# A change to a kernel

A Trainium2 kernel in Tile. Each change is traced through the code before it is run; then its result is given, and at the end why.

## The inputs

From the reference program:

~~~python
D_MODEL = 1024
BATCH = 1
SEQ = 512
DEPTH = 2
GRID_W = 64
CTX_LEN = 256
N_AB = (DEPTH + 1) // 2
N_C = DEPTH // 2
A_HEADS = 8
A_KV_HEADS = 2
A_HEAD_DIM = 64
A_WIDTH = A_HEADS * A_HEAD_DIM
A_KV_WIDTH = A_KV_HEADS * A_HEAD_DIM
WINDOW = 128
Q_BLOCK = WINDOW
ROPE_BASE = 10000.0
B_WIDTH = D_MODEL // 2
CONV_W = 3
AB_IN_WIDTH = 2 * A_WIDTH + 2 * A_KV_WIDTH + 4 * B_WIDTH
AB_OUT_WIDTH = A_WIDTH + B_WIDTH
C_HEADS = 8
C_KEY_DIM = 128
C_VAL_DIM = D_MODEL // C_HEADS
C_F_WIDTH = C_HEADS * C_KEY_DIM
C_I_WIDTH = C_HEADS * C_VAL_DIM
C_IN_WIDTH = 3 * C_F_WIDTH + 2 * C_I_WIDTH
CHUNK = 32
DEEPNORM_ALPHA = (2 * DEPTH) ** 0.25
DEEPNORM_BETA = (8 * DEPTH) ** -0.25
LN_EPS = 1e-5
RMS_EPS = 1e-6
HEAD_DIM = 64
N_ATTN_HEADS = 8
N_KV_GROUPS = 2
GQA_RATIO = N_ATTN_HEADS // N_KV_GROUPS
ATTN_WIDTH = N_ATTN_HEADS * HEAD_DIM
N_MLP_GROUPS = 8
MLP_WIDTH = N_MLP_GROUPS * HEAD_DIM
MIX_WIDTH = ATTN_WIDTH + MLP_WIDTH
KV_WIDTH = N_KV_GROUPS * HEAD_DIM
N_BRANCH = 3
def setup_inputs(seed=0):
    out = dict(first_inputs(seed))
    for name, value in second_inputs(seed + 1).items():
        if name != "x":
            out[name + "_2"] = value
    return out
def setup_inputs(seed=0):
    import zlib
    import numpy as np
    out = dict(_drawn_inputs(seed))
    spreads = {}
    factors = {'ctx': 4.593,
     'sink_ab': 64.0,
     'gnorm_c': 8.0,
     'cmp_b1_2': 3.194,
     'gmlp_ln_g_2': 4.847,
     'gmlp_ln_b_2': 24.143,
     'conv_b_2': 2.672,
     'ple_norm_g_2': 7.341,
     'cmp_b2_2': 2.941}
    for name, (base, spread) in spreads.items():
        noise = np.random.default_rng([zlib.crc32(name.encode()), seed]).standard_normal(out[name].shape)
        drawn = base * np.exp(spread * noise) if base else spread * noise
        out[name] = __import__('jax').numpy.asarray(drawn.astype(out[name].dtype))
    for name, factor in factors.items():
        out[name] = (out[name] * factor).astype(out[name].dtype)
    return out
~~~

## The kernel

This version passes the check below. Parts that the changes do not touch are left out, as marked.

~~~python
import math
from contextlib import ExitStack
import numpy as np
import concourse.bass as bass
import concourse.tile as tile
from concourse import mybir
from concourse._compat import with_exitstack
F32 = mybir.dt.float32
F32R = mybir.dt.float32r
BF16 = mybir.dt.bfloat16
U8 = mybir.dt.uint8
AF = mybir.ActivationFunctionType
# ... lines 13 to 80 left out
def _pack(a):
# ... lines 82 to 100 left out
    for j in range(4):
        for b in (2304, 1280, 1792, 2816):
            cols.append(b + 128 * j + ar(128))
# ... lines 104 to 108 left out
    for h in range(8):
        for b in (1024, 2048, 0, 4096):
            cols.append(b + 128 * h + ar(128))
# ... lines 112 to 141 left out
    c.append(np.stack([_cols(a["c"][0]), _cols(a["c_ctx"])], 2).reshape(128, 16))
# ... lines 143 to 148 left out
    c.append(sk)
# ... lines 150 to 157 left out
class _Slots:
    def __init__(self, fill=()):
        self.fill, self.sides, self.debt = iter(fill), [], 0.0
    def side(self, steps):
        if next(steps, self) is not self:
            self.sides.append(steps)
# ... lines 164 to 169 left out
class _K:
    BANKS = {"mm": 2, "s": 3, "pt": 2, "o": 1}
# ... lines 172 to 181 left out
    def bk(self, tag, shape, name=None):
        return self.ps.tile(shape, F32, name=name or tag, tag=tag, bufs=self.BANKS[tag])
    def big(self, shape=(128, 512)):
        self.nbig += 1
        return self.bk(("mm", "mm", "s", "s", "s")[self.nbig % 5], list(shape), "bg")
# ... lines 187 to 213 left out
    def mm3(self, ps, w, x, k0=0, nk=8, first=True, last=True, c=128):
        for _ in self.mm3_steps(ps, w, x, range(k0, k0 + nk), first, last, c, k0):
# ... lines 216 to 293 left out
    def ada(self, b, tmp, tag="ada_sb", bufs=2):
# ... lines 295 to 306 left out
        pt = self.bk("pt", [128, 2, 128], "adat")
        for i in range(2):
            nc.tensor.transpose(pt[:, i, :], sb[:, 128 * i:128 * i + 128], self.ident)
        sums = tmp.tile([128, 2, 2], F32, name="ada_s", tag="ada_s", bufs=2)
        nc.vector.tensor_reduce(sums, pt.rearrange("p i (g j) -> p i j g", g=4)[:, :, 0:2, :], axis=AX.X, op=ALU.add)
# ... lines 312 to 319 left out
        to = self.h[:, 0:2, :].rearrange("p a b -> p (a b)")
# ... lines 321 to 344 left out
    def layer_norm(self, r, l, tmp, done):
        for _ in self.layer_norm_steps(r, l, tmp, done):
            pass
    def layer_norm_steps(self, r, l, tmp, done, total=None, bank="o", tag="nq"):
        nc = self.nc
        W = 256
# ... lines 351 to 355 left out
        mu = self.bk(bank, [128, W], "mu")
# ... lines 357 to 365 left out
        rs = self.rstd(sq, W, self.mean1k, LN_EPS / ALPHA ** 2, tmp, bank)
# ... lines 367 to 371 left out
    def sumsq(self, piece, W, tmp, tag="nq", fold=None):
        s = []
        for i in range(4):
            s.append(tmp.tile([128, 2, W], F32, name="nq", tag=tag, bufs=4))
# ... lines 376 to 384 left out
    def ab(self, sx, sc):
# ... lines 386 to 388 left out
        with ExitStack() as s1, ExitStack() as s2:
# ... lines 390 to 396 left out
            with ExitStack() as s3:
                dense = self.ab_dense(s3, hx, hc, qst, qc, kst, vt, sga, ob)
                next(dense)
                late = self.pool(s3, "ab_l")
                with self.tc.manual_schedule(engines={mybir.EngineType.PE}):
                    self.ab_units(late, qst, qc, kst, vt, sga, _Slots(dense))
# ... lines 403 to 418 left out
            latents = self.project8_steps(d["wo_ab"], self.operand(cx), [slice(0, S)], out, banks=["pt", "mm", "s", "s", "mm", "s", "s", "s"])
# ... lines 420 to 423 left out
            for _ in latents:
# ... lines 425 to 431 left out
    def ab_units(self, at, qst, qc, kst, vt, sga, slot):
        blocks = [(qc, n, S, []) for n in range(2)]
        for n in range(4):
            blocks.append((qst, n, 0, [(n + e, {-1: 1, 0: None, 1: 0}[e]) for e in (-1, 0, 1) if 0 <= n + e < 4]))
        units = [(blk, rp) for blk in blocks for rp in range(2)]
        last = None
        for unit in units + [None]:
# ... lines 439 to 444 left out
            if last:
                (_, n0, t0_, lb0), rp0, P = last
                keys = [4, 5] + [b for b, _ in lb0]
# ... lines 448 to 468 left out
    def turned(self, at, P, kk):
        nc = self.nc
        out = []
        for kb in kk:
            pt = self.bk("pt", [128, 512])
            for g in range(2):
                for i in range(2):
                    c = (2 * g + i) * 128
                    nc.tensor.transpose(pt[:, c:c + 128], P[g][:, i, kb * 128:(kb + 1) * 128], self.ident)
            out.append(at.tile([128, 512], F32, name="ptS", tag="ptS", bufs=3))
            self.nc.scalar.copy(out[-1], pt)
# ... lines 480 to 491 left out
    def ab_dense(self, st, hx, hc, qst, qc, kst, vt, sga, ob):
# ... lines 493 to 497 left out
        pss = [self.big() for _ in range(3)]
        psc = [self.big((128, 256)) for _ in range(2)] + [self.bk("pt", [128, 256])]
# ... lines 500 to 525 left out
        def proj(m):
            if m < 3:
                return ((pss[m], slice(0, S)), (psc[m], slice(S, T)))
            if m >= 9:
                for b in [b for _, b in zip(range(1), more)]:
                    self.ada_rest(b, at)
            if m < 6:
                w = self.wsplit(d["w_ab"][m])
                p, pc = self.big(), self.bk("pt", [128, 256])
            else:
                w = next(wq)
                p, pc = self.bk("mm", [128, S]), self.bk("mm", [128, 256])
# ... lines 538 to 560 left out
        for a, b in ((0, 4), (4, 6)):
            pv = self.bk("pt", [128, 4, 128])
# ... lines 563 to 602 left out
    def ab_unit(self, at, q, kst, rp, lb):
        nc = self.nc
        nb = len(lb)
        W = 256 + 128 * nb
        nr = 3 if nb else 2
        P = []
        for g in range(2):
# ... lines 610 to 617 left out
            if nb:
                parts.append((1, 256, lb[0][0] * 128, 128 * nb, [(i, m) for i, (_, m) in enumerate(lb) if m is not None],
# ... lines 620 to 651 left out
            P.append(p_)
# ... lines 653 to 655 left out
    def project8(self, *args):
        for _ in self.project8_steps(*args):
            pass
    def project8_steps(self, src, x, passes, evac, after=None, banks=None):
        for pi, sl in enumerate(passes):
# ... lines 661 to 676 left out
    def c_ctx(self, hc, norm):
        nc, d = self.nc, self.d
        xc = [lambda k, t=t: t[:, k, :] for t in hc]
        with ExitStack() as s2:
# ... lines 681 to 687 left out
            for h in range(8):
                pst = self.bk("s", [128, 2, 128])
                for dr in range(2):
                    next(steps, None)
                    next(steps, None)
                    p = self.bk("mm", [128, L])
# ... lines 694 to 708 left out
                    pt = self.bk("pt", [128, 2, 128])
                    for t in range(2):
                        nc.tensor.transpose(pt[:, t, :], kk[:, 128 * t:128 * t + 128], self.ident)
                    ks = tp.tile([128, 2, 128], F32, name="ks", tag="ks", bufs=3)
                    nc.scalar.copy(ks, pt)
# ... lines 714 to 717 left out
    def token_major(self, src, nn, xf, ts, bank, evac):
        nc = self.nc
        for n in range(nn):
            pss = [bank() for _ in ts]
# ... lines 722 to 731 left out
    def c_main(self, hx):
# ... lines 733 to 735 left out
        with ExitStack() as s2:
# ... lines 737 to 744 left out
            def proj(m):
                p = self.bk("mm", [128, S])
                self.mm3(p, self.wsplit(d["w_c"][m]), xx)
                return p
            for _ in self.head_in(0, tp, proj):
# ... lines 750 to 760 left out
    def head_in(self, h, tp, proj):
# ... lines 762 to 782 left out
        self.heads.append([KK, QQ, ff, kd, q])
        yield
    def head_gate(self, h, tp, proj):
# ... lines 786 to 789 left out
        self.heads[0].append(g)
# ... lines 791 to 827 left out
    def head_out(self, h, tp, iv):
# ... lines 829 to 833 left out
        for dr in range(2):
            pt = self.bk("pt", [128, 4, 128])
            for c in range(4):
                nc.tensor.transpose(pt[:, c, :], KK[:, dr, 128 * c:128 * c + 128], self.ident)
            kts.append(tp.tile([128, 4, 128], F32, name="kt", tag="kt", bufs=2))
            nc.scalar.copy(kts[dr], pt)
            nc.gpsimd.tensor_copy(st_[dr][:, 3 * dr, :], self.sctx[:, dr, h, :])
        for dr in range(2):
            order = [0, 1, 2, 3] if dr == 0 else [3, 2, 1, 0]
            pk = self.bk("pt", [128, 4, 128])
# ... lines 844 to 860 left out
        pt = self.bk("pt", [128, 4, 128])
        for c in range(4):
            nc.tensor.transpose(pt[:, c, :], on[:, c, :], self.ident)
        nc.vector.tensor_mul(self.oy[:, h, :], pt.rearrange("p a b -> p (a b)"), g)
    def c_out(self, cp):
# ... lines 866 to 868 left out
        for sl in HALVES:
# ... lines 870 to 872 left out
        kw = [[self.te.tile([128, 1024], F32R, name="kw", tag=t, bufs=b) for _ in range(2)]
              for t, b in (("kqc", 3), ("kq", 2), ("ff", 2))]
        for hf, sl in enumerate(HALVES):
            bank = ("o", "pt")[hf]
            total = cp.tile([128, 256], F32, name="total", tag="total", bufs=2)
            order = range(8)
            if hf:
                order = [*kept, *(m for m in range(8) if m not in kept)]
            for i, m in enumerate(order):
                w = (kept.pop(m) if m in kept else self.wsplit(self.d["wo_c"][m])) if hf or not 3 <= m < 6 else None
# ... lines 883 to 896 left out
            steps = self.layer_norm_steps(r, 1, cp, lambda k, xn: None, [total], bank, "lq")
# ... lines 898 to 902 left out
            self.norm_out(nrm, "pre_mix", 0, sl, sq, bank)
    def norm_in(self, *args):
        now(self.norm_in_steps(*args))
    def norm_in_steps(self, tmp, gain, l, sl):
# ... lines 907 to 909 left out
        for _ in range(4):
# ... lines 911 to 913 left out
    def norm_out(self, tmp, gain, l, sl, sq, bank="o", dst=None):
        pr = self.rstd(sq, sl.stop - sl.start, self.mean1k, NORM_EPS, tmp, bank)
        self.normed(tmp, pr, lambda k: self.h[:, k, sl], lambda k: self.c(gain, 8 * l + k), range(8), sl, dst)
    def scaled_in(self, gain, l, sl, dst=None, ks=range(8)):
# ... lines 918 to 929 left out
    def normed(self, tmp, pr, src, g, ks, sl, dst=None):
# ... lines 931 to 967 left out
    def group(self, srcs, banks, more=None, slot=None):
        pss = [self.bk(b, [128, S]) for _, b in zip(srcs, banks)]
        wq = self.wqueue([*srcs, *srcs])
        for sl in HALVES:
            x = [lambda k, t=t: t[:, k, sl] for t in self.a]
            for p in pss:
                for k, _ in enumerate(self.mm3_steps(p[:, sl], next(wq), x)):
# ... lines 975 to 979 left out
    def mixer(self, l, at):
# ... lines 981 to 995 left out
        with ExitStack() as sl_, ExitStack() as sg:
# ... lines 997 to 1016 left out
            if True:
                for hf in self.nsa(lp, qst, kst, kcst, vv, vcz, gt, cmask, slot):
                    slot.side(self.mix_norm(l, "attn_g", self.ao, 0, hf, True, 4 if hf else 2))
# ... lines 1020 to 1038 left out
                self.up = self.group([wu[i] for i in range(self.GROUP)], ("mm", "mm", "s", "s", "s", "pt", "pt"), slot=slot)
                assert not slot.sides
# ... lines 1041 to 1043 left out
    def mix_norm(self, l, gain, src, k0, hf, quick=False, wait=2):
        nc, tmp = self.nc, self.nrm
        sq = [tmp.tile([128, 2, 256], F32, name="msq", tag="nq", bufs=4) for _ in range(2)]
# ... lines 1047 to 1050 left out
        for _ in range(wait):
            yield
        pr = yield from self.rstd_steps([sq[0][:, 0, :]], 256, self.mean512, NORM_EPS * (1 if quick else 4), tmp, "pt")
        g = lambda k: self.c(gain, 4 * l + k - k0)
        if quick:
            return self.normed(tmp, pr, lambda k: src[:, k - k0, :], g, range(k0, k0 + 4), HALVES[hf])
        pr_ = tmp.tile([128, 256], F32, name="pr", tag="nt", bufs=4)
        nc.scalar.copy(pr_, pr)
        for k in range(k0, k0 + 4):
            t = tmp.tile([128, 256], F32, name="nt", tag="nt", bufs=4)
            nc.gpsimd.tensor_mul(t, src[:, k - k0, :], pr_)
            hi, lo = (x[:, k, HALVES[hf]] for x in self.a)
# ... lines 1063 to 1065 left out
    def mixer_in(self, l, at, gp, u, qst, kst, kcst, vv, vcz, gt):
# ... lines 1067 to 1071 left out
        ptt = lambda n, s: self.bk("pt", s, n)
# ... lines 1073 to 1095 left out
        with self.tc.issue_after(self.hold) if l else ExitStack():
            nc.vector.tensor_mul(ws, ws, tri[:, None, :].to_broadcast([128, 8, 128]))
        v = gp.tile([128, 4, S], F32, name="v")
        def proj(m, bank=self.big):
            p = bank()
# ... lines 1101 to 1127 left out
        zv = lambda ts, bank: self.token_major(d[f"w_zv{l}"], 1, lambda k, b, t: self.a[b][:, k, 128 * t:128 * t + 128], ts,
                                               bank, gln_evac)
        zv((0, 1), lambda: self.bk("mm", [128, 512]))
# ... lines 1131 to 1133 left out
        pg = self.bk("pt", [128, S])[0:24, :]
        gr = dict(zip(order, self.group([wi[m] for m in order], ("s", "s", "s", "mm", "mm"), (pg, wgs))))
# ... lines 1136 to 1171 left out
        def spatial(i, hf):
            p = self.bk("mm", [128, 2, 2, 128])
            for j in range(2):
                for c in range(2):
                    for e in range(2):
                        g = 4 * i + 2 * j + e
                        nc.tensor.matmul(p[64 * e:64 * e + 64, j, c, :], v[:, 2 * hf + c, 64 * g:64 * g + 64], ws[:, g, :],
# ... lines 1179 to 1181 left out
            x = u[:, 2 * i:2 * i + 2, HALVES[hf]].rearrange("p j (c t) -> p j c t", c=2)
            nc.gpsimd.tensor_mul(x, x, t)
            return 1200
        def rest(wq, slot):
            def ublock(j):
                p = self.bk("mm", [128, S])
# ... lines 1188 to 1191 left out
            pss = [self.bk("mm", [128, S]) for _ in range(2)]
# ... lines 1193 to 1205 left out
            for hf in range(2):
                for i in range(2):
                    yield spatial(i, hf)
                slot.side(self.mix_norm(l, "mlp_g", u[:, :, HALVES[hf]], 4, hf))
        yield rest
        pv = []
        for b in range(2):
            pv.append(proj(12 + b, lambda: self.bk("s", [128, S])))
# ... lines 1214 to 1216 left out
        vs = [ev("v_") for _ in range(2)]
# ... lines 1218 to 1250 left out
    def mixer_out(self, l, at):
# ... lines 1252 to 1257 left out
        def half(wq, sl):
            for m in range(8):
                p = self.bk(("mm", "mm", "s")[m % 3], [128, 256])
                yield from self.mm3_steps(p, next(wq), [lambda k, t=t: t[:, k, sl] for t in self.a], (4, 5, 6, 7, 0, 1, 2, 3))
                evac(m, sl, p)
        def after(sl):
# ... lines 1264 to 1268 left out
            for _ in range(12):
# ... lines 1270 to 1345 left out
    def nsa_turned(self, at, pc):
        nc = self.nc
        ptc = at.tile([128, 2, 128], F32, name="ptc", tag="ptc", bufs=1)
        pt = self.bk("pt", [128, 2, 128])
        for g in range(2):
            nc.tensor.transpose(pt[:, g, :], pc[:, 4 * g:4 * g + 4, :].rearrange("p a b -> p (a b)"), self.ident)
        nc.scalar.copy(ptc, pt)
        return ptc
    def nsa_scores(self, at, n, rp, b, qst, kst, gt):
        nc = self.nc
        q0 = 128 * n
        W = 128 * (n + 1)
        sm = at.tile([128, 2, 2], F32, name="sm", tag="sm", bufs=4)
        P = []
        for g in range(2):
# ... lines 1361 to 1373 left out
            P.append(p_)
# ... lines 1375 to 1393 left out
    def ffn_main(self, l, hp, fp):
        nc, d = self.nc, self.d
        ax = [lambda k, t=t: t[:, k, :] for t in self.a]
        fh = [hp.tile([128, NF, S], F32R, name=f"fh{i}") for i in range(2)]
        ev = lambda n: fp.tile([128, S], F32, name=n, tag="ev", bufs=4)
        def conv(m, p):
            t = ev("cv")
            cw = lambda i: self.c("conv_w", (3 * l + i) * 44 + m)
            nc.scalar.activation(t, p, AF.Identity, bias=self.c("conv_b", 44 * l + m), scale=cw(2))
            for i, s in ((1, 1), (0, 2)):
                nc.vector.scalar_tensor_tensor(t[:, s:], p[:, :S - s], cw(i), t[:, s:], op0=ALU.mult, op1=ALU.add)
            return t
        pend = []
        def done(m, p):
            q = self.nrm.tile([128, S], F32, name="q", tag="nq", bufs=4)
            nc.vector.tensor_mul(q, p, self.rr)
            pend.append(conv(m, q))
            if m % 2:
                a, b = pend
                pend.clear()
                nc.scalar.activation(a, a, AF.Silu)
                nc.gpsimd.tensor_mul(a, a, b)
                self.split(fh[0][:, m // 2, :], fh[1][:, m // 2, :], a)
        wu = d[f"wup{l}"]
        for m, p in enumerate(self.up):
            done(m, p)
        for m in range(self.GROUP, 2 * NF):
            p = self.big()
            self.mm3(p, self.wsplit(wu[m]), ax)
            done(m, p)
        fg = self.ap.tile([128, 8, S], F32, name="ffg", tag="a0", bufs=1)
        acc = self.nrm.tile([128, S], F32, name="acc", tag="acc", bufs=1)
        evac = self.post_evac(self.nrm, fg, acc, "post_ffn", l)
        pl = [[None] * 2, [None] * 2]
        for k in range(2):
            t = self.wload(d["pT"][l, k])
            for j in range(2):
                pl[j][k] = fp.tile([128, S], F32R, name="pl", tag="ev", bufs=4)
            self.split(pl[0][k], pl[1][k], t)
        wd = d[f"wdn{l}"]
        cuts = ((0, 8), (8, 15), (15, 22))
        wq = self.wqueue([wd[m, :, 128 * a:128 * b] for m in range(8) for a, b in cuts])
        with self.tc.manual_schedule(engines={mybir.EngineType.PE}):
            for m in range(8):
                p = self.bk("mm", [128, S])
                for a, b in cuts:
                    self.mm3(p, next(wq), [lambda k, t=t: t[:, k, :] for t in fh], a, b - a, a == 0, b == NF)
                evac(m, slice(0, S), p)
        return fg, acc, pl
    def ple(self, l, fp, fg, acc, pl):
        nc, d = self.nc, self.d
        if l == 0:
            pa = [self.ap.tile([128, 2, 8, 256], F32R, name="paA", tag="a1", bufs=1), fp.tile([128, 2, 8, 256], F32R, name="paB")]
            part = lambda j, hf: pa[hf][:, j, :, :]
        else:
            pa = [self.ap.tile([128, 8, S], F32R, name="paA", tag="a1", bufs=1), fp.tile([128, 8, S], F32R, name="paB")]
            part = lambda j, hf: pa[j][:, :, HALVES[hf]]
        rr = fp.tile([128, S], F32, name="rrp")
        pp = fp.tile([128, 8, S], F32, name="pp")
        wp = [self.wsplit(d[f"wpp{l}"][k]) for k in range(2)]
        wg = d[f"wpg{l}"]
        keep = lambda: [fp.tile([128, 1024], F32R, name="kw", tag="kw", bufs=10) for _ in range(2)]
        ws = {0: self.wsplit(wg[0])}
        ws.update((m, self.wsplit(wg[m], *keep())) for m in (1, 2))
        def added():
            for _ in range(2):
                yield
            pr = yield from self.rstd_steps([acc], S, self.mean1k, NORM_EPS, self.nrm)
            with self.tc.manual_schedule(engines={mybir.EngineType.DVE}):
                lows = []
                for hf, sl in enumerate(HALVES):
                    for i in range(4):
                        v, h = fg[:, 2 * i:2 * i + 2, sl], self.h[:, 2 * i:2 * i + 2, sl]
                        nc.vector.tensor_mul(v, v, pr[:, None, sl].to_broadcast([128, 2, 256]))
                        nc.vector.tensor_add(h, h, v)
                        for args in lows:
                            nc.vector.scalar_tensor_tensor(*args, op0=ALU.mult, op1=ALU.subtract)
                        lows = []
                        for k in (2 * i, 2 * i + 1):
                            x, g = self.h[:, k, sl], self.c("ple_norm", 8 * l + k)
                            hi, lo = (part(j, hf)[:, k, :] for j in range(2))
                            nc.scalar.activation(hi, x, AF.Copy, scale=g)
# ... lines 1476 to 1494 stand in the diff
                for i, (k, a, b) in enumerate([(k, a, b) for k in range(2) for a, b in ((0, 0), (0, 1), (1, 0))]):
                    nc.tensor.matmul(p, wp[k][a][:, 128 * m:128 * m + 128], pl[b][k], start=i == 0, stop=i == 5)
# ... lines 1497 to 1502 stand in the diff
            nc.vector.scalar_tensor_tensor(t, t, 1.0, pp[:, m, sl], op0=ALU.add, op1=ALU.mult)
            nc.vector.scalar_tensor_tensor(self.h[:, m, sl], t, 0.5, self.h[:, m, sl], op0=ALU.mult, op1=ALU.add)
            if l == 1:
                nc.sync.dma_start(self.out[m, :, sl], self.h[:, m, sl])
        def half(p, w, hf, **kw):
            return self.mm3_steps(p, w, [lambda k, j=j: part(j, hf)[:, k, :] for j in range(2)], **kw)
        def gates():
            first = range(3)
            ps = [self.bk(b, [128, S]) for b in ("mm", "mm", "s")]
            for hf, sl in enumerate(HALVES):
                for i in range(4):
                    for m in first:
                        for w in half(ps[m][:, sl], [t[:, 256 * i:] for t in ws[m]], hf, ks=(2 * i, 2 * i + 1), first=i == 0,
                                      last=i == 3, k0=2 * i):
                            yield w
# ... lines 1518 to 1533 stand in the diff
                    self.new_a()
                    slot.side(self.norm_in_steps(self.nrm, "pre_mix", 1, sl))
        def all_of(*its):
            for x in its:
                yield from x
        slot = _Slots(all_of(projected(), gates()))
        with self.tc.manual_schedule(engines={mybir.EngineType.PE}):
            slot.side(added())
            while True:
                slot(1400)
                if slot.debt == 0.0:
                    break
            assert not slot.sides
        if l == 0:
            self.norm_in(self.nrm, "pre_mix", 1, HALVES[1])
        self.tap(f"he{l}", self.h)
    def program(self, st):
        self.begin(st)
        with ExitStack() as sx:
            with ExitStack() as s1:
                with ExitStack() as s2:
                    hx, hc, norm = self.ab(sx, s2)
                    self.sctx = self.pool(s1, "sctx").tile([128, 2, 8, 128], F32, name="sctx")
                    self.c_ctx(hc, norm)
                self.te = self.pool(sx, "ce", side="right")
                self.oy = self.pool(sx, "oy", side="right").tile([128, 8, S], F32, name="oy")
                self.c_main(hx)
                self.tap("oy", self.oy)
            self.ap = self.pool(st, "b2a")
            self.nrm = self.pool(st, "b2t")
            self.new_a()
            with ExitStack() as s1:
                self.c_out(self.pool(s1, "co"))
        self.tap("h0", self.h)
        self.block2(st)
@with_exitstack
def kernel_body(ctx: ExitStack, tc: tile.TileContext, d: dict, out: bass.AP):
    _K(tc, d, out).program(ctx)
def kernel(**inputs):
    import concourse.bacc as _bacc
    from concourse.bass_utils import run_bass_kernel_spmd as _run
    arrays = _pack(inputs)
    nc = _bacc.Bacc("TRN2", target_bir_lowering=False, num_devices=1)
    d = {n: nc.dram_tensor(f"in_{n}", a.shape, mybir.dt.from_np(a.dtype), kind="ExternalInput").ap()
         for n, a in arrays.items()}
    out = nc.dram_tensor("out_h", [8, 128, S], F32, kind="ExternalOutput").ap()
    with tile.TileContext(nc, schedule_with_timeline_sim=True) as tc:
        kernel_body(tc, d, out)
    r = _run(nc, [{f"in_{n}": a for n, a in arrays.items()}], core_ids=[0])
    h = r.results[0]["out_h"]
    return np.ascontiguousarray(h.reshape(D, S).T)[None]
~~~

## The check

Each version is built for the chip and then run in the instruction-level simulator with its race detector on. The run must end, and the outputs must be finite and agree with the reference within bounds. A version can fail by a data race, a semaphore race, a deadlock, NaN or inf, wrong values, a read of memory that it has not written, or a refusal by the build. The simulator fills memory that was never written with NaN and refuses most reads of bytes that still belong to an earlier tile. Tile gives a tile its slot at its first write; tiles of one tag take their slots in the order in which the code first writes them, while other ready work may be reordered; a deadlock over slots is found when the kernel is built. The race detector takes semaphore waits and drains, with what follows from them, as order. Queue order serves between TensorE's matmuls and transposes, except in the row-tile case below; on another engine it does not order a compute instruction's write after an earlier compute instruction's read, whatever the distance. It also counts as data races, when nothing orders them, two engines on one PSUM bank and 32-partition quadrant, reads included; two matmuls from different row tiles of one tiling mode into one bank and quadrant; and two Pool instructions in which different Q7 cores both read or both write the same 16 partitions, the cores being counted from each operand's start partition. A wait on an engine's compute instruction covers its earlier compute instructions. Most reads of SBUF or PSUM bytes last written under another tensor's name are refused, padding included.

## Change 1, to the kernel above

~~~diff
--- before.py
+++ after.py
@@ -1476,19 +1476,23 @@
                             lows.append((lo, x, g, hi))
                 for args in lows:
                     end = nc.vector.scalar_tensor_tensor(*args, op0=ALU.mult, op1=ALU.subtract)
-            self.hold = end.ins
-            with self.tc.issue_after(self.hold):
                 sqs = []
                 for n, sl in enumerate(HALVES):
                     ws[3 + n] = self.wsplit(wg[3 + n], *keep())
                     sqs.append(self.sumsq(lambda i, t: nc.scalar.activation(t, self.h[:, 2 * i:2 * i + 2, sl], AF.Square), 256,
                                           fp if n else self.nrm, "sq" if n else "nq", fold=nc.vector))
+            self.hold = end.ins
+            with self.tc.issue_after(self.hold):
                 ws[5] = self.wsplit(wg[5], *keep())
             for n, sl in enumerate(HALVES):
-                for _ in range(1 if n else 15):
+                for _ in range(1 if n else 18):
                     yield
                 nc.scalar.copy(rr[:, sl], (yield from self.rstd_steps(sqs[n], 256, self.mean1k, NORM_EPS, self.nrm)))
+            scaled.append(True)
+            for x in gated:
+                gate(*x)
             self.tap(f"hf{l}", self.h)
+        gated, scaled = [], []
         def projected():
             for m in range(8):
                 p = self.bk(("mm", "s", "pt")[m % 3], [128, S])
@@ -1497,6 +1501,9 @@
                 nc.scalar.copy(pp[:, m, :], p)
                 yield 1361
         def gate(m, sl, p):
+            if not scaled:
+                gated.append([m, sl, p])
+                return
             t = fp.tile([128, S], F32, name="gt", tag="gt", bufs=2)[:, :sl.stop - sl.start]
             nc.vector.tensor_mul(t, p, rr[:, sl])
             nc.scalar.activation(t, t, AF.Tanh, scale=0.5)
@@ -1518,16 +1525,18 @@
             for m in first:
                 gate(m, slice(0, S), ps[m])
             ws.update((m, self.wsplit(wg[m])) for m in (6, 7))
-            bank = lambda m: ("s", "s", "mm", "mm", "s")[m - 3]
+            bank = lambda m, late=False: ("s", "s", *(("mm", "mm", "s") if l or late else ("pt", "pt", "mm")))[m - 3]
             if l:
                 for m in range(3, 8):
+                    assert scaled or m < 5
                     p = self.bk(bank(m), [128, S])
                     yield from self.mm3_steps(p, ws[m], [lambda k, x=x: x[:, k, :] for x in pa])
                     gate(m, slice(0, S), p)
                 return
             for hf, sl in enumerate(HALVES):
                 for m in range(3, 8):
-                    p = self.bk(bank(m), [128, 256])
+                    assert scaled or m < 7
+                    p = self.bk(bank(m, hf), [128, 256])
                     yield from half(p, ws[m], hf)
                     gate(m, sl, p)
                 if hf == 0:
~~~

### Trace

1. The diff, hunk by hunk.
- Hunk 1a: the `ws[3 + n]` splits (tag "kw") and both `sumsq` calls (tags "nq", "sq") move from `issue_after(self.hold)` into the DVE `manual_schedule` block. Only `ws[5]` stays under `issue_after`.
- Hunk 1b: the yields before the first `rstd_steps` go from 15 to 18. After both `rr` copies come `scaled.append(True)` and a loop calling `gate` on `gated`.
- Hunk 2: `gate` stores its arguments and returns while `scaled` is empty.
- Hunk 3: `bank` gains `late`. For l=0, hf=0 the PSUM tags for m=3..7 become s, s, pt, pt, mm. Two asserts are added.

2. Hunk 1a. The moved lines read `self.h`, written by `tensor_add(h, h, v)` earlier in the same block, so trace order keeps the write first. "kw" takes two tiles each for m=1..5, 10 tiles for `bufs=10`, as before. The first "nq" tiles could wait on slots held by earlier "nq" tiles, such as `q` in `ffn_main`, but those and their readers are traced above them. The bodies of `sumsq` and `wsplit` are left out. The engines and operands are unchanged.

3. The names. `gated, scaled = [], []` stands after `def added()`, but it runs before `slot.side(added())`, so both closures find the lists. The drain runs with `scaled` non-empty, so `gate` takes its full path and does not append to the list being iterated.

4. Can a gate read `rr` too early? An immediate gate runs only after `scaled.append(True)`, and a deferred one runs in the loop below it. Both follow the two `nc.scalar.copy(rr[:, sl], ...)`. `pp` is written by `projected()`, which `all_of` exhausts before `gates()` starts.

5. The step count. `_Slots.__call__`, `mm3_steps` and `rstd_steps` are left out, so the pace is an estimate from printed constants.
- A fill step such as `yield 1361` is about one `slot(1400)`, so a side advances about once per call. `side` consumes the first yield itself.
- `projected()` gives 8 calls.
- The first trio runs 2 halves × 4 i × 3 m = 24 pieces, each 2 k × 3 matmuls of 256 columns. A projected step is 6 matmuls of 512 columns for 1361, so a piece is about 680 and the trio about 16,300, or 12 calls. The trio's gates are traced near call 20.
- In the old code `gate(m, slice(0, S), ps[m])` read all of `rr`, so `added()` finished by then. With r yields per `rstd_steps`, it took 2 + r + 15 + r + 1 + r = 18 + 3r calls (one for each yield, with the one that runs to the end in place of the one that `side` makes), which is at most about 20. So r is about 1.
- The new code takes 21 + 3r, about 24 calls, about three after the trio.

6. What is traced in those three calls, about 4,200 units?
- l=0: a unit is 24 matmuls of 256 columns, about 2,720. Three calls cover m=3 and part of m=4. `assert scaled or m < 7` is tested only after four units, about 10,900 units or 8 calls, which leaves several calls of margin.
- l=1: a unit is 24 matmuls of 512 columns, about 5,440. `assert scaled or m < 5` is tested after two units, again about 8 calls past the trio. The drain falls in m=3.
Both asserts hold on this estimate, even if r were 2.

7. Do held banks close a cycle over slots? `BANKS` gives mm 2, s 3, pt 2, o 1. PE runs in trace order inside `manual_schedule(engines={PE})`.
- The trio holds mm, mm, s until the deferred `tensor_mul(t, p, rr[:, sl])`, which needs the `rstd_steps` matmuls on PE.
- Those use `rstd_steps(sqs[n], 256, ...)` without a bank argument. The default is unprinted; the neighbouring defaults are `bank="o"`, and the change puts nothing in "o".
- l=0, hf=0: m=3 and m=4 take the two free s slots. Projected's s tiles (m=1, 4, 7) are released by their `nc.scalar.copy(pp...)`. m=5 and m=6 take pt, freed the same way. m=7 needs mm, and the assert places `scaled` and the drain ahead of it in the trace.
- l=1: m=3 and m=4 take s, and m=5 needs mm after the assert.
No matmul that waits for a held slot is queued ahead of the `rstd` matmuls.

8. Can a unit finish between `scaled.append(True)` and the drain? No yield separates them, so they are traced as one step. A unit in progress, such as m=4, has its `gate` called afterwards and run directly. Every (m, sl) is therefore gated once. For l=1 each gate also issues its `dma_start(self.out[m, :, sl], ...)`, so all eight rows are stored.

9. Are the stored arguments still valid? `[m, sl, p]` holds the values at the call, with `p` a distinct tile per unit. Its slot stays allocated until the deferred read, since Tile releases a tile after all its accessors.

10. Does anything read `self.h` before a deferred gate updates it?
- `sumsq` must see `h` before the gates, and it is traced earlier.
- `norm_in_steps(..., sl)` at `if hf == 0:` must see all eight gated rows. It follows m=7, which the assert places after the drain.
- `self.tap(f"hf{l}", ...)` now follows some gates. Its body is left out, and the output is written only by the gate's DMA.

11. The remaining l=0 banks. With `late=hf` equal to 1 the tags are s, s, mm, mm, s, the old sequence. By then every gate is immediate. Does pt clash with the side? `norm_in_steps` starts after the hf=0 units, whose pt tiles are already gated. Each tile is [128, 256] fp32, 1 KiB, padded to its own bank. The Trainium skill, "PSUM — Partial Sum Buffer", warns that two engines on one bank and quadrant collide; here each bank's DVE read depends on its own matmuls, and the next tile in the slot waits for the release.

12. `ws.update(... for m in (6, 7))` is now traced before the trio's gates. Those splits reuse default weight slots last read by PE for `wp`, in projected matmuls that do not depend on a gate. "gt" has 2 slots and its tiles are written in drain order, each freed by its own last `scalar_tensor_tensor`. No new SBUF tile is added.

13. Weighing. No fault follows from the printed lines. The riskiest new access is the deferred read of the trio's mm banks. It is closed by `assert scaled or m < 7` and `assert scaled or m < 5`, which keep any new mm tile behind the drain. The remaining risk is an assert firing at build time, but step 6 leaves several calls of margin. A smaller risk is a slot cycle from the fixed DVE order in unprinted helpers. The forecast is a pass.

Verdict before the run: it passes the check (chance of passing: 77 in 100).

### Result

The version passed the check.

## Why change 1 passed

A near version read memory that it had not written, or went out of bounds:

~~~text
RuntimeError: Attempt to read data for sbuf tensor rrp_14414 (id: 1818) accessed memory that's potentially conflicting with
  - fh0_12180 (line 1397, id: 1528)
~~~

From that version to this one:

~~~diff
--- before.py
+++ after.py
@@ -1489,5 +1489,9 @@
                     yield
                 nc.scalar.copy(rr[:, sl], (yield from self.rstd_steps(sqs[n], 256, self.mean1k, NORM_EPS, self.nrm)))
+            scaled.append(True)
+            for x in gated:
+                gate(*x)
             self.tap(f"hf{l}", self.h)
+        gated, scaled = [], []
         def projected():
             for m in range(8):
@@ -1498,4 +1502,7 @@
                 yield 1361
         def gate(m, sl, p):
+            if not scaled:
+                gated.append([m, sl, p])
+                return
             t = fp.tile([128, S], F32, name="gt", tag="gt", bufs=2)[:, :sl.stop - sl.start]
             nc.vector.tensor_mul(t, p, rr[:, sl])
@@ -1522,4 +1529,5 @@
             if l:
                 for m in range(3, 8):
+                    assert scaled or m < 5
                     p = self.bk(bank(m), [128, S])
                     yield from self.mm3_steps(p, ws[m], [lambda k, x=x: x[:, k, :] for x in pa])
@@ -1528,4 +1536,5 @@
             for hf, sl in enumerate(HALVES):
                 for m in range(3, 8):
+                    assert scaled or m < 7
                     p = self.bk(bank(m, hf), [128, 256])
                     yield from half(p, ws[m], hf)
~~~

The weak point is the read `nc.vector.tensor_mul(t, p, rr[:, sl])` in `gate`. `rr` ("rrp") is written only by `nc.scalar.copy(rr[:, sl], ...)` in `added()`, a side generator that advances in step with the matmul trace. Raising the yields from 15 to 18 delays those copies by three side steps, while `gate(m, slice(0, S), ps[m])` stays where it was and reads both halves of `rr`.

The rule comes from the code and the check: dependencies follow trace order, so a read traced before the first write does not wait for that write, and the simulator refuses most reads of bytes that still belong to an earlier tile. The near version lacks the guard, and its message shows this: `rrp_14414` is read while its bytes still belong to `fh0_12180` from `ffn_main`. The message does not name the instruction; the multiply in `gate` is the only printed reader of `rr`, and the first three gates are traced before all others. In the old kernel the 15 yields evidently let both copies be traced first.

Here `if not scaled: gated.append([m, sl, p]); return` holds those gates, and `scaled.append(True)` with the drain loop follows both copies. While mm, mm, s are held, the units that precede the next mm tile take s, s, pt, pt (l=0) or s, s (l=1). `assert scaled or m < 7` and `assert scaled or m < 5` keep the next mm tile behind the drain. Removing only the asserts: not run.

On a chip. No chip run of this version is shown, and a pass in the simulator leaves that open.

The trace in hindsight. Step 4 decided it: every gate follows both `rr` copies, the read that the near version broke. Step 7 closed the slot question. 

Steps 5 and 6 rested on left-out lines (`_Slots.__call__`, `mm3_steps`, `rstd_steps`), and their call counts remain estimates; step 7 guessed the default bank "o", and step 12 guessed which weight slots the left-out `wsplit` reuses. The pass settles that neither assert fired and that the build found no slot cycle. The near version's failure supports step 5's estimate that the copies now come after the trio's gates. Step 13 ranked the held mm banks as the riskiest access; the run shown ties the demonstrated risk to the `rr` read instead.

To carry over. When a change delays an interleaved generator that holds a tile's first write, check that every reader of that tile is still traced after the write. If readers are deferred, count the PSUM slots they hold against the tags allocated before the drain.
